# A change to a kernel

A Trainium2 kernel in raw Bass for eight cores. Each change is traced through the code before it is run; then its result is given, and at the end why.

## The inputs

From the reference program:

~~~python
D_MODEL = 1024
BATCH = 16
SEQ = 2048
DEPTH = 1
N_MEM = 256
D_CONV = D_MODEL
CONV_WIDTH = 3
FOX_HEAD_DIM = 128
FOX_HEADS = D_MODEL // FOX_HEAD_DIM
FOX_WIDTH = FOX_HEADS * FOX_HEAD_DIM
XA_HEADS = 4
XA_HEAD_DIM = D_MODEL // XA_HEADS
XA_WIDTH = XA_HEADS * XA_HEAD_DIM
D_FF = -(-8 * D_MODEL // (3 * 256)) * 256
Q_BLOCK = 128
EPS = 1e-6
IN_SPLITS = (D_CONV, D_CONV, D_CONV, FOX_WIDTH, FOX_WIDTH, FOX_WIDTH, XA_WIDTH,
             D_MODEL, D_MODEL, D_MODEL, FOX_HEADS)
IN_COLS = sum(IN_SPLITS)
def setup_inputs(seed: int = 0) -> dict:
    key = jax.random.key(seed)
    ks = jax.random.split(key, 24)
    f32 = jnp.float32
    nrm = lambda k, shape, fan: jax.random.normal(k, shape, f32) * fan ** -0.5
    gain = lambda k, shape: 1.0 + 0.02 * jax.random.normal(k, shape, f32)
    L = DEPTH
    return {
        "x": jax.random.normal(ks[0], (BATCH, SEQ, D_MODEL), f32),
        "mem": jax.random.normal(ks[1], (BATCH, N_MEM, D_MODEL), f32),
        "norm1_g": gain(ks[2], (L, D_MODEL)),
        "w_in": nrm(ks[3], (L, D_MODEL, IN_COLS), D_MODEL),
        "conv_w": nrm(ks[4], (L, CONV_WIDTH, D_CONV), CONV_WIDTH),
        "conv_b": 0.02 * jax.random.normal(ks[5], (L, D_CONV), f32),
        "fox_f_bias": 2.0 + 2.0 * jax.random.uniform(ks[6], (L, FOX_HEADS), f32),
        "fox_q_g": gain(ks[7], (L, FOX_HEAD_DIM)),
        "fox_k_g": gain(ks[8], (L, FOX_HEAD_DIM)),
        "mem_norm_g": gain(ks[9], (L, D_MODEL)),
        "w_mem_kv": nrm(ks[10], (L, D_MODEL, 2 * XA_WIDTH), D_MODEL),
        "xa_q_g": gain(ks[11], (L, XA_HEAD_DIM)),
        "xa_k_g": gain(ks[12], (L, XA_HEAD_DIM)),
        "w_br_conv": nrm(ks[13], (L, D_CONV, D_MODEL), D_CONV),
        "w_br_fox": nrm(ks[14], (L, FOX_WIDTH, D_MODEL), FOX_WIDTH),
        "w_br_xa": nrm(ks[15], (L, XA_WIDTH, D_MODEL), XA_WIDTH),
        "w_o": nrm(ks[16], (L, D_MODEL, D_MODEL), D_MODEL),
        "norm2_g": gain(ks[17], (L, D_MODEL)),
        "w_ffn_in": nrm(ks[18], (L, D_MODEL, 2 * D_FF), D_MODEL),
        "w_ffn_out": nrm(ks[19], (L, D_FF, D_MODEL), D_FF),
    }
~~~

## The kernel

This version passes the check below. Parts that the changes do not touch are left out, as marked.

~~~python
import math
from contextlib import ExitStack
import numpy as np
import concourse.bass as bass
import concourse.mybir as mybir
from concourse.bass_utils import run_bass_kernel_spmd
F32 = mybir.dt.float32
BF16 = mybir.dt.bfloat16
AF = mybir.ActivationFunctionType
ALU = mybir.AluOpType
N_CORES = 8
D = 1024
S = 2048
NB = 2
NT = S // 128
KC = D // 128
NMEM = 256
DFF = 2816
NF = DFF // 128
IN_COLS = 10248
OFF_CB, OFF_CC, OFF_CV, OFF_FQ, OFF_FK, OFF_FV, OFF_XQ, OFF_GA, OFF_GB, OFF_GC, OFF_FF = (
    0, 1024, 2048, 3072, 4096, 5120, 6144, 7168, 8192, 9216, 10240)
EPS = 1e-6
NEG = -30000.0
V_STEP = 130
V_END = 8 * NT * V_STEP
BOUNDARY_SHARE = 3.0
SCALE_FOX = 1.0 / math.sqrt(128.0)
SCALE_XA = 1.0 / 16.0
GATE_OFF = {"fox": OFF_GB, "conv": OFF_GA, "xa": OFF_GC}
FOX_BLOCKS = [(qb, j) for qb in range(4) for j in range(4 * qb + 4)]
class Engine:
    def __init__(self, e):
        self.e = e
        self.passed = {}
    def wait_ge(self, sem, value):
        if self.passed.get(id(sem), 0) < value:
            self.passed[id(sem)] = value
            self.e.wait_ge(sem, value)
def weave(main, side, every):
    out = []
    side = list(side)
    n = 0
    for chunk in main:
        out.append(chunk)
        n += 1
        if side and n % every == 0:
            out.append(side.pop(0))
    return out + side
def norm_front(i):
    return [("nsq", i), ("nln", i), ("nrs", i), ("xn", i)]
def turned_by_dma(i):
    which, b, t = i
    return which == "1" and b > 0 or which == "2" and t >= 8
def norm_back(i):
    return [("dtr", i)] if turned_by_dma(i) else [("tr", i), ("tre", i)]
def order_norm1(b):
    out = []
    for t in range(NT):
        loads_ = range(3) if t == 0 else range(t + 2, min(t + 3, NT))
        out.append([("xload", ("1", b, n)) for n in loads_] + norm_front(("1", b, t))
                   + (norm_back(("1", b, t - 1)) if t else []))
    out.append(norm_back(("1", b, NT - 1)))
    return out
def order_v(b):
    out = []
    for t in range(NT):
        out.append(([("vones", b)] if t == 0 else []) + [("mm", ("v", b, t, 0)), ("vev0", (b, t)), ("mm", ("v", b, t, 1)), ("vev1", (b, t)),
                    ("wf", (b, t))])
    return out
def order_first_head(b):
    units = [(which, T) for T in range(4) for which in (0, 1)]
    decay = {1: [("lfadd", b), ("lfexp", b), ("lfln", b)], 3: [("dz", b), ("dzev", b)],
             4: [("dc", b), ("dcev", b)], 5: [("de", b), ("deev", b), ("bias", b)]}
    out = []
    for u in range(len(units) + 1):
        chunk = []
        if u < len(units):
            k = ("kq", b, 0) + units[u]
            chunk += [("mm", k), ("sq", k)] + ([("kqn", k)] if units[u][0] == 0 else [])
        if u > 0:
            k = ("kq", b, 0) + units[u - 1]
            chunk += [("ss", k), ("rln", k), ("rs", k)] + ([("kqn", k)] if units[u - 1][0] == 1 else [])
        out.append(chunk + decay.get(u, []))
    return out
def fox_filler(b, h):
    out = []
    due = {}
    def add(key, behind):
        out.append([("part", key)])
        out.append([("mm", key)])
        for late, what in behind:
            due.setdefault(len(out) - 1 + late, []).extend(what)
    def unit(which, T):
        k = ("kq", b, h + 1, which, T)
        if which == 0:
            add(k, [(0, [("sq", k), ("kqn", k)]), (2, [("ss", k), ("rln", k), ("rs", k)])])
        else:
            add(k, [(0, [("sq", k)]), (2, [("ss", k), ("rln", k)]), (3, [("rs", k), ("kqn", k)])])
    for T in range(4):
        k = (b, h, T)
        if h < 7:
            unit(0, T)
        add(("cc",) + k, [(0, [("ccev", k)])])
        taps = [("tap2", k)], [("tap1", k)], [("tap0", k)]
        if h < 7:
            behind = [(1, taps[0]), (2, taps[1]), (3, taps[2])]
        else:
            behind = [(1, taps[0] + taps[1]), (2, taps[2])]
        add(("cv",) + k, [(0, [("uhead", k), ("umul", k)])] + behind)
        if h < 7:
            unit(1, T)
        add(("cb",) + k, [(0, [("yconv", k)])])
    for n in sorted(due):
        if n < len(out):
            out[n] = [s for s in due[n] if s[0] == "ss"] + out[n] + [s for s in due[n] if s[0] != "ss"]
        else:
            out.append(due[n])
    return out
def order_fox(b):
    seq = [(h, i) for h in range(8) for i in range(len(FOX_BLOCKS))]
    out = [[("qk", (b, 0, 0)), ("exp", (b, 0, 0)), ("qk", (b, 0, 1)), ("exp", (b, 0, 1))]]
    late = []
    for h in range(8):
        filler = fox_filler(b, h)
        share = [BOUNDARY_SHARE if j == 4 * qb + 3 else 1.0 for qb, j in FOX_BLOCKS]
        total, so_far, given = sum(share), 0.0, 0
        for i, (qb, j) in enumerate(FOX_BLOCKS):
            chunk = [("pv", (b, h, i))] + (late.pop(0) if late else [])
            if j == 4 * qb + 3:
                k = (b, h, qb)
                chunk += [("orec", k), ("onorm", k + (0,)), ("onorm", k + (1,))]
                late = [[("ytr", k), ("yfox", k)]]
            n = h * len(FOX_BLOCKS) + i + 2
            if n < len(seq):
                chunk += [("qk", (b,) + seq[n]), ("exp", (b,) + seq[n])]
            so_far += share[i]
            upto = round(len(filler) * so_far / total)
            for piece in filler[given:upto]:
                chunk += piece
            given = upto
            out.append(chunk)
    return out + late
def order_merge(b, name):
    out = []
    for f in range(KC):
        for T in range(4):
            k = (name, b, f, T)
            chunk = [("mm", ("gate",) + k), ("gsig", k), ("mm", ("proj",) + k), ("gmul", k)]
            if name != "fox":
                chunk.append(("madd", k))
            out.append(chunk)
    return out
def order_mem(b):
    out = [[("xload", ("m", b, 0)), ("xload", ("m", b, 1))], norm_front(("m", b, 0)),
           norm_front(("m", b, 1)) + norm_back(("m", b, 0)),
           norm_back(("m", b, 1))]
    for hx in range(4):
        k = [("mk", b, hx, c) for c in range(2)]
        out.append([("mm", k[0]), ("sq", k[0]), ("mm", k[1]), ("sq", k[1]), ("ss", ("mk", b, hx)),
                    ("rln", ("mk", b, hx)), ("rs", ("mk", b, hx)), ("kqn", k[0]), ("kqn", k[1])])
    for half in range(2):
        for mt in range(2):
            out.append([("mm", ("mv", b, half, mt)), ("mvev", (b, half, mt))])
    return out
def order_xa(b):
    seq = [(hx, T) for hx in range(4) for T in range(4)]
    out = []
    for n in range(len(seq) + 2):
        chunk = []
        if n < len(seq):
            hx, T = seq[n]
            for c in range(2):
                k = ("xq", b, hx, c, T)
                chunk += [("mm", k), ("sq", k)]
        if 0 <= n - 1 < len(seq):
            for mc in range(2):
                k = (b,) + seq[n - 1] + (mc,)
                chunk += [("xqk", k), ("xexp", k)]
        if n >= 2:
            k = (b,) + seq[n - 2]
            chunk += [("xl", k), ("xlln", k), ("xlrec", k)]
            for c in range(2):
                chunk += [("xpv", k + (c,)), ("yxa", k + (c,))]
        if n < len(seq):
            k = ("xq", b) + seq[n]
            chunk += [("ss", k), ("rln", k), ("rs", k)]
            chunk += [("kqn", ("xq", b, seq[n][0], c, seq[n][1])) for c in range(2)]
        out.append(chunk)
    return out
def order_wo(b):
    def mms(t):
        return [("mm", ("wo", b, t, 0)), ("mm", ("wo", b, t, 1))]
    def sums(t):
        i = ("2", b, t)
        return [("woadd", (b, t, 0)), ("woadd", (b, t, 1)), ("x1st", (b, t)), ("nsq", i), ("nln", i), ("nrs", i)]
    out = [mms(0) + mms(1) + sums(0)]
    for t in range(NT):
        chunk = []
        if t + 2 < NT:
            chunk += mms(t + 2)
        if t + 1 < NT:
            chunk += sums(t + 1)
        chunk.append(("xn", ("2", b, t)))
        if t + 5 < NT:
            chunk.append(("xload", ("2", b, t + 5)))
        if t:
            chunk += norm_back(("2", b, t - 1))
        out.append(chunk)
    out.append(norm_back(("2", b, NT - 1)))
    return out
def order_ffn_in(b, hb):
    out = []
    for f in range(NF):
        for T2 in range(2):
            k = (b, hb, f, T2)
            out.append([("mm", ("fg",) + k), ("silu", k), ("mm", ("fu",) + k), ("fmul", k)])
    return out
def order_ffn_out(b, hb):
    tiles = [(half, tl) for half in range(2) for tl in range(8)]
    out = [[("yload", (b, hb) + tiles[n]) for n in range(3)]]
    for n, tile in enumerate(tiles):
        k = (b, hb) + tile
        out.append(([("yload", (b, hb) + tiles[n + 3])] if n + 3 < len(tiles) else [])
                   + [("mm", ("fo",) + k), ("foadd", k), ("ost", k)])
    return out
def order_all():
    chunks = []
    for b in range(NB):
        if b == 0:
            n1 = order_norm1(0)
            v = order_v(0)
            chunks += n1[:3] + v[:1] + [[("cols", 0), ("colsev", 0)]] + weave(n1[3:], v[1:], 1)
        else:
            chunks += order_v(b)
        chunks += order_first_head(b) + order_fox(b)
        chunks += order_merge(b, "fox") + weave(order_merge(b, "conv"), order_mem(b), 2)
        chunks += order_xa(b) + [[("xload", ("2", b, t)) for t in range(5)]] + order_merge(b, "xa")
        wo = order_wo(b)
        chunks += wo[:10] + weave(order_ffn_in(b, 0), wo[10:], 5)
        rest = order_ffn_out(b, 0) + order_ffn_in(b, 1) + order_ffn_out(b, 1)
        chunks += weave(rest, order_norm1(b + 1), 4) if b + 1 < NB else rest
    return [step for chunk in chunks for step in chunk]
def build_program():
    nc = bass.Bass("TRN2", target_bir_lowering=False)
    def din(name, shape):
        return nc.dram_tensor(name, shape, F32, kind="ExternalInput").ap()
    x_d = din("x", [NB * S, D])
    mem_d = din("mem", [NB * NMEM, D])
    n1g_d = din("norm1_g", [1, D])
    w_in = din("w_in", [D, IN_COLS])
    conv_w_d = din("conv_w", [3, D])
    conv_b_d = din("conv_b", [1, D])
    fbias_d = din("fox_f_bias", [1, 8])
    fqg_d = din("fox_q_g", [1, 128])
    fkg_d = din("fox_k_g", [1, 128])
    mng_d = din("mem_norm_g", [1, D])
    wmkv = din("w_mem_kv", [D, 2 * D])
    xqg_d = din("xa_q_g", [1, 256])
    xkg_d = din("xa_k_g", [1, 256])
    wbr = {"conv": din("w_br_conv", [D, D]), "fox": din("w_br_fox", [D, D]), "xa": din("w_br_xa", [D, D])}
    wo_d = din("w_o", [D, D])
    n2g_d = din("norm2_g", [1, D])
    wfi = din("w_ffn_in", [D, 2 * DFF])
    wfo = din("w_ffn_out", [DFF, D])
    c_ident = din("c_ident", [128, 128])
    c_utri = din("c_utri", [128, 128])
    c_mjj = din("c_mjj", [128, 128])
    c_mjji = din("c_mjji", [128, 128])
    c_mneg = din("c_mneg", [128, 128])
    out_d = nc.dram_tensor("out", [NB * S, D], F32, kind="ExternalOutput").ap()
    steps = order_all()
    nth = {}
    per_kind = {}
    for step in steps:
        per_kind[step[0]] = per_kind.get(step[0], 0) + 1
        nth[step] = per_kind[step[0]]
    def stationary_chunks(kind, b, rest, p, src, c0):
        return {(kind, b) + rest + (p,): (8, src[:, c0 + p * 256:c0 + (p + 1) * 256])}
    chunks = {}
    for b in range(NB):
        for half in range(2):
            for kh in range(2):
                rows_, cols_ = slice(kh * 512, (kh + 1) * 512), slice(half * 512, (half + 1) * 512)
                chunks[("v", b, half, kh)] = (4, w_in[rows_, OFF_FV + half * 512:OFF_FV + (half + 1) * 512])
                chunks[("wo", b, half, kh)] = (4, wo_d[rows_, cols_])
                chunks[("mv", b, half, kh)] = (4, wmkv[rows_, D + half * 512:D + (half + 1) * 512])
            for hb in range(2):
                for kh in range(6):
                    chunks[("fo", b, hb, half, kh)] = (4 if kh < 5 else 2, wfo[kh * 512:min((kh + 1) * 512, DFF), cols_])
        for p in range(4):
            for kind, src, c0 in (("k", w_in, OFF_FK), ("q", w_in, OFF_FQ), ("cc", w_in, OFF_CC), ("cv", w_in, OFF_CV),
                                  ("cb", w_in, OFF_CB), ("mk", wmkv, 0), ("xq", w_in, OFF_XQ)):
                chunks.update(stationary_chunks(kind, b, (), p, src, c0))
            for name in ("fox", "conv", "xa"):
                chunks.update(stationary_chunks("gate", b, (name,), p, w_in, GATE_OFF[name]))
                chunks.update(stationary_chunks("proj", b, (name,), p, wbr[name], 0))
        for hb in range(2):
            for p in range(NF // 2):
                chunks.update(stationary_chunks("fg", b, (hb,), p, wfi, 0))
                chunks.update(stationary_chunks("fu", b, (hb,), p, wfi, DFF))
    def chunks_of(k):
        what = k[0]
        if what in ("v", "wo", "mv"):
            b, half = (k[1], k[2]) if what == "mv" else (k[1], k[3])
            return [(what, b, half, kh) for kh in range(2)]
        if what == "fo":
            return [k[:4] + (kh,) for kh in range(6)]
        if what == "kq":
            _, b, h, which, T = k
            return [("kq"[which], b, h // 2)]
        if what in ("xq", "mk"):
            return [k[:3]]
        if what in ("gate", "proj"):
            _, name, b, f, T = k
            return [(what, b, name, f // 2)]
        if what in ("fg", "fu"):
            return [k[:3] + (k[3] // 2,)]
        return [(what, k[1], k[2] // 2)]
    opens, closes = {}, {}
    for n, (kind, k) in enumerate(steps):
        if kind in ("part", "mm"):
            for c in chunks_of(k):
                opens.setdefault(c, n)
                closes[c] = n
    loads = sorted(opens, key=lambda c: (opens[c], chunks_of(steps[opens[c]][1]).index(c)))
    W_PLACES = [("B", i) for i in range(6)], [("U", i) for i in range(4)], [("Z", i) for i in range(5)]
    w_place, w_value, w_free = {}, {}, {}
    w_count, held = {}, {}
    for c in loads:
        what, b = c[0], c[1]
        if c == ("k", b, 0) and b:
            for place_ in W_PLACES[1]:
                held[place_] = (steps.index(("mm", ("fu", b - 1, 1, NF - 1, 1))), None)
        if c == ("fg", b, 0, 0):
            for place_ in W_PLACES[2]:
                held[place_] = (steps.index(("mm", ("proj", "xa", b, 7, 3))), None)
        allowed = (W_PLACES[1] if what in ("k", "q") else W_PLACES[0] + W_PLACES[2]
                   if what in ("fg", "fu", "fo") or what == "v" and b else W_PLACES[0])
        p = min(allowed, key=lambda x: held.get(x, (-1, None))[0])
        w_free[c] = held.get(p)
        assert w_free[c] is None or w_free[c][0] < opens[c]
        w_place[c] = p
        held[p] = (closes[c], c)
        w_count[p] = w_count.get(p, 0) + 16
        w_value[c] = w_count[p]
    place, before = {}, {}
    users = {}
    def take(step, ring, at, freed_by):
        place[step] = at
        before[step] = users.get((ring, at))
        users[(ring, at)] = freed_by
    turn = {}
    def next_of(name, of):
        turn[name] = turn.get(name, -1) + 1
        return of[turn[name] % len(of)]
    TR = 7
    mm_frees = {"v": lambda k: ("vev0", k[1:3]) if k[3] == 0 else ("vev1", k[1:3]),
                "kq": lambda k: ("kqn", k), "mk": lambda k: ("kqn", k), "xq": lambda k: ("kqn", k),
                "gate": lambda k: ("gsig", k[1:]), "proj": lambda k: ("gmul", k[1:]),
                "mv": lambda k: ("mvev", k[1:]), "cc": lambda k: ("ccev", k[1:]), "cv": lambda k: ("umul", k[1:]),
                "cb": lambda k: ("yconv", k[1:]), "wo": lambda k: ("woadd", k[1:]),
                "fg": lambda k: ("silu", k[1:]), "fu": lambda k: ("fmul", k[1:]), "fo": lambda k: ("foadd", k[1:])}
    G_RING = ("G", (5, 6, 7))
    mm_ring = {"kq": G_RING, "cc": G_RING, "cv": G_RING, "cb": G_RING, "mk": ("mk", (4, 5)), "mv": ("mk", (4, 5)),
               "wo": ("wo", (3, 4, 5, 6)), "fg": ("F", (0, 1, 2)), "fu": ("F", (0, 1, 2))}
    XA_RING = ("X", (4, 5, 6, 7))
    begun = set()
    for step in steps:
        kind, k = step
        if kind in ("part", "mm"):
            if k not in begun:
                take(("mm", k), "bank", next_of(*mm_ring.get(k[0], ("P", (0, 1, 2, 3)))), mm_frees[k[0]](k))
                begun.add(k)
        elif kind == "ss":
            ring = {"kq": ("S", (0, 1, 2)), "mk": ("mss", (6,)), "xq": XA_RING}[k[0]]
            take(step, "bank", next_of(*ring), ("rln", k))
        elif kind == "tr":
            take(step, "bank", TR, ("tre", k))
        elif kind == "wf" and k[1] == 0:
            take(step, "bank", 4, ("lfadd", k[0]))
        elif kind in ("dz", "dc", "de"):
            take(step, "bank", {"dz": 3, "dc": 3, "de": 4}[kind], (kind + "ev", k))
        elif kind == "cols":
            take(step, "bank", 5, ("colsev", 0))
        elif kind == "qk":
            take(step, "bank", next_of("S", (0, 1, 2)), ("exp", k))
        elif kind == "xqk":
            take(step, "bank", next_of(*XA_RING), ("xexp", k))
        elif kind == "xpv":
            take(step, "bank", next_of(*XA_RING), ("yxa", k))
        elif kind == "xl":
            take(step, "bank", next_of(*XA_RING), ("xlln", k))
        elif kind == "pv" and FOX_BLOCKS[k[2]][1] == 0:
            qb = FOX_BLOCKS[k[2]][0]
            take(step, "bank", 3, ("onorm", (k[0], k[1], qb, 0)))
            take(("pv2", k), "bank", 4, ("onorm", (k[0], k[1], qb, 1)))
        elif kind == "ytr":
            take(step, "bank", next_of("S", (0, 1, 2)), ("yfox", k))
        elif kind == "xload":
            if k[0] == "2":
                take(step, "xt", next_of("xt5", range(5)), ("x1st", k[1:]))
            else:
                take(step, "xt", next_of("xt3", range(3)), ("xn", k))
        elif kind == "yload":
            take(step, "yt", next_of("yt", (0, 1, 2, 3)), ("ost", k))
        elif kind == "nsq":
            take(step, "st", next_of("st", (0, 1, 2, 3)), ("xn", k))
        elif kind == "xn":
            take(step, "xnb", next_of("xnb", (0, 1)), ("dtr" if turned_by_dma(k) else "tr", k))
        elif kind == "sq":
            end = ("ss", k[:-1]) if k[0] == "mk" else ("ss", (k[0], k[1], k[2], k[4])) if k[0] == "xq" else ("ss", k)
            take(step, "sq", next_of("sq", (0, 1)), end)
        elif kind == "rln":
            end = k if k[0] == "kq" else k[:3] + (1,) + k[3:]
            if k[0] != "kq" or k[3] == 1:
                take(step, "tmp", next_of("tmp01", (0, 1)), ("kqn", end))
        elif kind == "xlln":
            take(step, "tmp", next_of("tmp23", (2, 3)), ("yxa", k + (1,)))
        elif kind == "lfadd":
            take(step, "tmp", 5, ("bias", k))
        elif kind == "orec":
            take(step, "tmp", next_of("tmp45", (4, 5)), ("ytr", k))
        elif kind == "gsig":
            take(step, "tmp", next_of("tmpg", (2, 3, 4, 5)), ("gmul", k) if k[0] == "fox" else ("madd", k))
        elif kind == "ccev":
            take(step, "tmp", 2, ("umul", k))
# ... lines 428 to 446 left out
    for step in steps:
        kind, k = step
        if kind in ("xload", "x1st"):
            s = place[step if kind == "xload" else ("xload", ("2",) + k)]
            xt_count[s] += 16
            xt_value[step] = (s, xt_count[s])
# ... lines 453 to 460 left out
    with ExitStack() as es:
        def sb(name, shape, dt):
            return es.enter_context(nc.sbuf_tensor(name, shape, dt))
        def ps(name, shape, dt):
            return es.enter_context(nc.psum_tensor(name, shape, dt))
        def semaphore(name):
            return es.enter_context(nc.semaphore(name))
        sem = {kind: semaphore("s_" + kind) for kind in per_kind if kind not in ("part", "xload", "yload", "x1st", "ost", "dtr")}
        s_dtr = [semaphore(f"dtr{i}") for i in range(2)]
        s_w = {p: semaphore(f"dw{p[0]}{p[1]}") for ps_ in W_PLACES for p in ps_}
        s_x = [semaphore(f"dx{i}") for i in range(5)]
        s_y = [semaphore(f"dy{i}") for i in range(4)]
        s_gt, s_wf = semaphore("dgt"), semaphore("dwf")
        s_consta, s_constb = semaphore("dconstA"), semaphore("dconstB")
        s_rawcols = semaphore("s_rawcols")
        s_ones, s_ident = semaphore("s_ones"), semaphore("s_ident")
        def at(kind, what):
            return sem[kind], nth[(kind, what)]
        def transposed(i):
            if turned_by_dma(i):
                s, value = dtr_value[i]
                return s_dtr[s], value
            return at("tre", i)
        regions = [sb("R0", [128, 16384], BF16), sb("R1", [128, 16384], BF16)]
        fm = [r[:].rearrange("p (a b) -> p a b", a=KC) for r in regions]
        VYC = sb("VYC", [128, V_END + 16384], BF16)
# ... lines 487 to 490 left out
        W = sb("W", [128, 6 * 2048], BF16)
# ... lines 492 to 495 left out
        pbs = [sb(f"pb{i}", [128, 512], BF16) for i in range(4)]
        sqs = [sb(f"sq{i}", [128, 512], BF16) for i in range(2)]
        us = [sb(f"u{i}", [128, 514], F32) for i in range(2)]
        sts = [sb(f"st{i}", [128, 4], F32) for i in range(4)]
# ... lines 500 to 525 left out
        def H(b):
            return fm[b % 2]
        def G(b):
            return fm[(b + 1) % 2]
        def V_tile(h, j):
            c0 = (h * NT + j) * V_STEP
            return VYC[:, c0:c0 + 129]
        def o_block(q):
            return bank[3 + q // 2][:, (q % 2) * 129:(q % 2 + 1) * 129]
        def o_pair(half):
            return bank[3 + half][:, 0:258].rearrange("p (a b) -> p a b", b=129)
        def yfox_tile(h):
            c0 = (h - 1) * NT * V_STEP
            return Q0[:] if h == 0 else VYC[:, c0:c0 + 2048]
        def yq_tile(k):
            t = tmps[place[("orec", k)]]
            return t[:, 0:256].bitcast(BF16), t[:, 256:260]
        def chunk_tile(c):
            where, i = w_place[c]
            if where == "B":
                flat = W[:, i * 2048:(i + 1) * 2048]
            elif where == "U":
                flat = regions[(c[1] + 1) % 2][:, 8192 + i * 2048:8192 + (i + 1) * 2048]
            else:
                flat = VYC[:, 22528 + i * 2048:22528 + (i + 1) * 2048]
            return flat.rearrange("p (a b) -> p a b", a=4 if c[0] in ("v", "wo", "mv", "fo") else 8)
        def col(i):
            return cols[:, i:i + 1]
        def kq_tile(b, which, h):
            s = 2 * (h % 2) + which
            return regions[(b + 1) % 2][:, s * 2048:(s + 1) * 2048]
        def key_scales(h, T):
            return key_scale[:, (h % 2) * NT + T * 4:(h % 2) * NT + T * 4 + 4]
        def xq_tile(hx):
            c0 = 8192 + (hx % 2) * 4096
            return VYC[:, c0:c0 + 4096].rearrange("p (a b) -> p a b", a=2)
        def tcols(T):
            return slice(T * 512, (T + 1) * 512)
        def norm_dst(i):
            which, b, t = i
            return (memT_v if which == "m" else H(b))[:, :, t * 128:(t + 1) * 128]
        def rms_tile(step):
            return tmps[place[step]]
        def slot_of_norm(i):
            return sts[place[("nsq", i)]]
        def tmp_of(kind, k):
            return tmps[place[(kind, k)]]
# ... lines 573 to 577 left out
        def sync_program(e):
# ... lines 579 to 581 left out
            for step in steps:
                kind, k = step
                if kind == "xload":
                    which, b, t = k
                    if gain_no[(which, b)] > n_gain:
# ... lines 587 to 609 left out
                elif kind == "dtr":
# ... lines 611 to 614 left out
                    else:
                        e.wait_ge(*at("mm", ("gate", "xa", b, 7, 3)))
                    s, value = dtr_value[k]
                    nc.sync.dma_start_transpose(out=norm_dst(k), in_=xnbs[place[("xn", k)]][:]).then_inc(s_dtr[s], 16)
# ... lines 619 to 646 left out
        def pool_program(e):
            e = Engine(e)
            for n, c in enumerate(loads):
                kcn, src = chunks[c]
                if w_free[c]:
                    e.wait_ge(*at(*steps[w_free[c][0]]))
# ... lines 653 to 660 left out
        N_CONSTB = 16 * 11
        def tensor_program(e):
            e = Engine(e)
            def group(out, pairs, s):
                n = len(pairs)
                for i, (l, r) in enumerate(pairs):
                    m = nc.tensor.matmul(out, lhsT=l, rhs=r, start=(i == 0), stop=(i == n - 1))
                m.then_inc(s, 1)
            def operands(k):
# ... lines 670 to 681 left out
                if what == "fo":
                    _, b, hb, half, tl = k
                    return [(aT_v[:, f, tl * 128:(tl + 1) * 128], ws[f // 4][:, f % 4, :], cs[f // 4])
                            for f in range(NF)]
                if what == "mk":
                    _, b, hx, c = k
                    return [(ws[0][:, kc, c * 128:(c + 1) * 128], memT_v[:, kc, :], cs[0]) for kc in range(KC)]
                if what in ("fg", "fu"):
# ... lines 690 to 693 left out
                if what == "kq":
                    _, b, f, which, T = k
                elif what == "xq":
                    _, b, hx, f, T = k
                elif what in ("gate", "proj"):
                    _, name, b, f, T = k
                else:
                    _, b, f, T = k
                if what != "proj":
                    src = [H(b)[:, kc, tcols(T)] for kc in range(KC)]
                elif name == "fox":
                    src = [yfox_tile(kc)[:, tcols(T)] for kc in range(KC)]
                else:
# ... lines 707 to 709 left out
            for step in steps:
                kind, k = step
                free = before.get(step)
                if kind in ("ss", "tr", "wf", "dz", "dc", "de", "cols", "qk", "xqk", "xpv", "xl", "pv", "ytr") and free:
                    e.wait_ge(*at(*free))
                if kind in ("part", "mm"):
                    what = k[0]
                    out = bank[place[("mm", k)]]
                    if what == "mk":
                        out = out[:, 0:NMEM]
                    pairs = operands(k)
                    first = done_of.get(k, 0)
                    end = len(pairs) // 2 if kind == "part" else len(pairs)
                    done_of[k] = end
                    if first == 0:
# ... lines 725 to 729 left out
                        elif what == "proj":
                            _, name, b, f, T = k
                            if name == "fox":
                                e.wait_ge(*at("yfox", (b, 7, T)))
                            elif name == "conv":
                                e.wait_ge(*at("yconv", (b, 7, T)))
                            else:
                                e.wait_ge(*at("yxa", (b, 3, T, 1)))
                        elif what in ("mk", "mv"):
                            e.wait_ge(*transposed(("m", k[1], 1)))
                        elif what == "wo":
                            e.wait_ge(*at("madd", ("xa", k[1], 7, k[2] // 4)))
                        elif what in ("fg", "fu"):
                            e.wait_ge(*transposed(("2", k[1], k[2] * 8 + k[4] * 4 + 3)))
                        elif what == "fo":
                            e.wait_ge(*at("fmul", (k[1], k[2], NF - 1, k[4] // 4)))
                    for i in range(first, end):
                        l, r, c = pairs[i]
                        e.wait_ge(s_w[w_place[c]], w_value[c])
                        m = nc.tensor.matmul(out, lhsT=l, rhs=r, start=(i == 0), stop=(i == len(pairs) - 1))
                    if kind == "mm":
                        m.then_inc(sem["mm"], 1)
                elif kind == "ss":
                    if k[0] == "kq":
                        tiles, n = [("sq", k)], 512
                    elif k[0] == "mk":
                        tiles, n = [("sq", k + (c,)) for c in range(2)], NMEM
                    else:
                        tiles, n = [("sq", k[:3] + (c,) + k[3:]) for c in range(2)], 512
                    e.wait_ge(s_ones, 2)
                    for tile in tiles:
                        e.wait_ge(*at(*tile))
                    if k[0] == "kq" and k[3] == 0:
                        for i in range(4):
                            m = nc.tensor.matmul(bank[place[step]][:, i:i + 1],
                                                 lhsT=sqs[place[tiles[0]]][:, i * 128:(i + 1) * 128],
                                                 rhs=ones_bf[:, 0:1], start=True, stop=True)
                        m.then_inc(sem["ss"], 1)
                        continue
                    group(bank[place[step]][:, 0:n], [(ones_bf[:], sqs[place[tile]][:, 0:n]) for tile in tiles],
                          sem["ss"])
                elif kind == "tr":
                    e.wait_ge(s_ident, 1)
# ... lines 773 to 800 left out
                elif kind == "qk":
# ... lines 802 to 805 left out
                    s = bank[place[step]]
                    e.wait_ge(*at("kqn", ("kq", b, h, 0, j // 4)))
                    e.wait_ge(*at("kqn", ("kq", b, h, 1, qb)))
                    m = nc.tensor.matmul(s[:, c0:512], lhsT=kq_tile(b, 0, h)[:, j * 128:(j + 1) * 128],
                                         rhs=kq_tile(b, 1, h)[:, qb * 512 + c0:(qb + 1) * 512], start=True, stop=(r < 0))
# ... lines 811 to 835 left out
                elif kind == "xqk":
                    b, hx, T, mc = k
                    e.wait_ge(*at("kqn", ("mk", b, hx, 1)))
                    e.wait_ge(*at("kqn", ("xq", b, hx, 1, T)))
                    group(bank[place[step]], [(xa_kT[:, 2 * hx + c, mc * 128:(mc + 1) * 128],
                                               xq_tile(hx)[:, c, tcols(T)]) for c in range(2)], sem["xqk"])
                elif kind == "xl":
                    b, hx, T = k
                    e.wait_ge(*at("xexp", k + (1,)))
                    group(bank[place[step]], [(ones_bf[:], pbs[place[("xexp", k + (mc,))]][:]) for mc in range(2)],
                          sem["xl"])
                elif kind == "xpv":
                    b, hx, T, c = k
                    f = 2 * hx + c
                    e.wait_ge(*at("mvev", (b, 1, 1)))
                    e.wait_ge(*at("xexp", (b, hx, T, 1)))
                    group(bank[place[step]], [(xa_V[:, mc, f * 128:(f + 1) * 128],
                                               pbs[place[("xexp", (b, hx, T, mc))]][:]) for mc in range(2)],
                          sem["xpv"])
        def scalar_program(e):
# ... lines 856 to 867 left out
            for step in steps:
                kind, k = step
                free = before.get(step)
                if kind == "nsq":
                    st = slot_of_norm(k)
                    s, value = xt_value[("xload", k)]
                    if k[0] == "2":
                        e.wait_ge(*at("woadd", k[1:] + (1,)))
# ... lines 876 to 892 left out
                elif kind == "tre":
                    which, b, t = k
                    e.wait_ge(*at("tr", k))
                    if which == "2":
                        e.wait_ge(*at("mm", ("gate", "xa", b, 7, 3)))
                    elif which == "m":
                        e.wait_ge(*at("mm", ("proj", "fox", b, 7, 3)))
                    act(out=norm_dst(k), in_=bank_tr[:], func=AF.Copy).then_inc(sem["tre"], 1)
                elif kind == "vev0":
# ... lines 902 to 915 left out
                elif kind == "dzev":
                    e.wait_ge(*at("dz", k))
                    act(out=tmp_of("lfadd", k)[:, 128:256], in_=bank[3][:, 0:128], func=AF.Copy).then_inc(
                        sem["dzev"], 1)
                elif kind == "sq":
                    n = NMEM if k[0] == "mk" else 512
                    e.wait_ge(*at("mm", k))
                    if free:
                        e.wait_ge(*at(*free))
                    act(out=sqs[place[step]][:, 0:n], in_=bank[place[("mm", k)]][:, 0:n], func=AF.Square).then_inc(
                        sem["sq"], 1)
                elif kind == "rln":
                    n = NMEM if k[0] == "mk" else 512
                    e.wait_ge(*at("ss", k))
                    if free:
                        e.wait_ge(*at(*free))
                    if k[0] == "kq" and k[3] == 0:
                        _, b, h, _, T = k
                        if h >= 2 or b:
                            e.wait_ge(*at("exp", (b, h - 2, 39) if h >= 2 else (b - 1, h + 6, 39)))
                        act(out=key_scales(h, T), in_=bank[place[("ss", k)]][:, 0:4], func=AF.Ln, scale=1.0 / 128,
                            bias=EPS).then_inc(sem["rln"], 1)
                        continue
                    act(out=tmps[place[step]][:, 0:n], in_=bank[place[("ss", k)]][:, 0:n], func=AF.Ln,
                        scale=1.0 / 128 if k[0] == "kq" else 1.0 / 256, bias=EPS).then_inc(sem["rln"], 1)
                elif kind == "rs":
                    n = NMEM if k[0] == "mk" else 512
                    e.wait_ge(*at("rln", k))
                    if k[0] == "kq" and k[3] == 0:
                        t = key_scales(k[2], k[4])
                        act(out=t, in_=t, func=AF.Exp, scale=-0.5).then_inc(sem["rs"], 1)
                        continue
                    t = tmp_of("rln", k)
                    act(out=t[:, 0:n], in_=t[:, 0:n], func=AF.Exp, scale=-0.5).then_inc(sem["rs"], 1)
                elif kind == "exp":
                    b, h, i = k
# ... lines 952 to 954 left out
                    e.wait_ge(*at("qk", k))
                    e.wait_ge(*at("rs", ("kq", b, h, 0, j // 4)))
                    if free:
                        e.wait_ge(*at(*free))
# ... lines 959 to 1000 left out
        def vector_program(e):
# ... lines 1002 to 1006 left out
            for step in steps:
                kind, k = step
                free = before.get(step)
                if kind == "xn":
                    which, b, t = k
                    s, value = xt_value[("xload", k)]
                    e.wait_ge(s_gt, 16 * gain_no[(which, b)])
                    e.wait_ge(*at("nrs", k))
# ... lines 1015 to 1033 left out
                    nc.vector.tensor_copy(out=v_out[:, t, 4:8, 0:128], in_=bank[place[("mm", ("v", b, t, 1))]].rearrange(
                        "p (h c) -> p h c", h=4)).then_inc(sem["vev1"], 1)
# ... lines 1036 to 1060 left out
                elif kind == "bias":
# ... lines 1062 to 1072 left out
                    m.then_inc(sem["bias"], 1)
                elif kind == "kqn":
                    what = k[0]
                    e.wait_ge(*at("colsev", 0))
                    if what == "kq":
                        _, b, h, which, T = k
                        r = ("rln", k)
                        dst, g, n = kq_tile(b, which, h)[:, tcols(T)], col(38), 512
                        if h >= 2:
                            e.wait_ge(*at("qk", (b, h - 2, 39)))
                        elif b:
                            e.wait_ge(*at("mm", ("fu", b - 1, 1, NF - 1, 1)))
                    elif what == "mk":
                        _, b, hx, c = k
                        r = ("rln", k[:3])
                        dst, g, n = xa_kT[:, 2 * hx + c, :], col(36 + c), NMEM
                        e.wait_ge(*at("mm", ("proj", "fox", b, 7, 3)))
                    else:
                        _, b, hx, c, T = k
                        r = ("rln", ("xq", b, hx, T))
                        dst, g, n = xq_tile(hx)[:, c, tcols(T)], col(34 + c), 512
                        if hx >= 2:
                            e.wait_ge(*at("xqk", (b, hx - 2, 3, 1)))
                        else:
                            e.wait_ge(*at("mm", ("proj", "fox", b, 7, 3)))
                    if what == "kq" and which == 0:
                        e.wait_ge(*at("mm", k))
                        e.wait_ge(*at("sq", k))
                        nc.vector.tensor_copy(out=dst, in_=bank[place[("mm", k)]]).then_inc(sem["kqn"], 1)
                        continue
                    e.wait_ge(sem["rs"], nth[("rs", r[1])])
                    nc.vector.scalar_tensor_tensor(out=dst, in0=bank[place[("mm", k)]][:, 0:n], scalar=g,
                                                   in1=tmps[place[r]][:, 0:n], op0=ALU.mult, op1=ALU.mult).then_inc(
                        sem["kqn"], 1)
                elif kind == "orec":
                    b, h, qb = k
# ... lines 1109 to 1130 left out
                elif kind == "gmul":
# ... lines 1132 to 1135 left out
                    e.wait_ge(*at("mm", ("proj",) + k))
                    if name == "fox":
                        e.wait_ge(*at("qk", (b, 7, 39)))
                        e.wait_ge(*at("mm", ("kq", b, 7, 1, 3)))
                    dst = G(b)[:, f, tcols(T)] if name == "fox" else sg[:]
                    nc.vector.tensor_tensor(out=dst, in0=pr, in1=sg[:], op=ALU.mult).then_inc(sem["gmul"], 1)
                elif kind == "madd":
                    name, b, f, T = k
                    m = G(b)[:, f, tcols(T)]
                    e.wait_ge(*at("gmul", k))
                    if name == "xa":
                        e.wait_ge(*at("madd", ("conv", b, f, T)))
                    nc.vector.tensor_tensor(out=m, in0=tmp_of("gsig", k)[:], in1=m, op=ALU.add).then_inc(
                        sem["madd"], 1)
# ... lines 1150 to 1166 left out
                    nc.vector.tensor_tensor(out=us[T % 2][:, 2:514], in0=bank[place[("mm", ("cv",) + k)]],
                                            in1=tmp_of("ccev", k)[:], op=ALU.mult).then_inc(sem["umul"], 1)
# ... lines 1169 to 1189 left out
                    nc.vector.tensor_tensor(out=yc_v[:, f, tcols(T)], in0=bank[place[("mm", ("cb",) + k)]],
                                            in1=tmp_of("tap2", k)[:], op=ALU.mult).then_inc(sem["yconv"], 1)
                elif kind == "yxa":
                    b, hx, T, c = k
                    e.wait_ge(*at("xlrec", k[:3]))
                    e.wait_ge(*at("xpv", k))
                    e.wait_ge(*at("mm", ("proj", "conv", b, 7, 3)))
                    nc.vector.tensor_tensor(out=yc_v[:, 2 * hx + c, tcols(T)], in0=bank[place[("xpv", k)]],
                                            in1=tmp_of("xlln", k[:3])[:], op=ALU.mult).then_inc(sem["yxa"], 1)
                elif kind == "woadd":
                    b, t, half = k
                    s, value = xt_value[("xload", ("2", b, t))]
                    e.wait_ge(s_x[s], value)
                    e.wait_ge(*at("mm", ("wo",) + k))
                    x = xts[s][:, half * 512:(half + 1) * 512]
                    nc.vector.tensor_tensor(out=x, in0=bank[place[("mm", ("wo",) + k)]], in1=x, op=ALU.add).then_inc(
                        sem["woadd"], 1)
                elif kind == "fmul":
# ... lines 1208 to 1212 left out
                    else:
                        e.wait_ge(*at("mm", ("proj", "xa", b, 7, 3)))
                    nc.vector.tensor_tensor(out=aT_v[:, f, T2 * 512:(T2 + 1) * 512],
                                            in0=bank[place[("mm", ("fu",) + k)]], in1=tmp_of("silu", k)[:],
# ... lines 1217 to 1222 left out
                    nc.vector.tensor_tensor(out=x, in0=bank[place[("mm", ("fo",) + k)]], in1=x, op=ALU.add).then_inc(
                        sem["foadd"], 1)
        with nc.Block() as block:
            @block.sync
            def _(e):
                sync_program(e)
            @block.scalar
            def _(e):
                scalar_program(e)
            @block.vector
            def _(e):
                vector_program(e)
            @block.tensor
            def _(e):
                tensor_program(e)
            @block.gpsimd
            def _(e):
                pool_program(e)
    return nc
_NC_CACHE = {}
def _consts():
    ident = np.eye(128, dtype=np.float32)
    s = np.arange(128)
    utri = (s[:, None] <= s[None, :]).astype(np.float32)
    j = s // 8
    h = s % 8
    same_h = h[:, None] == h[None, :]
    mjj = (same_h & (j[:, None] < j[None, :])).astype(np.float32)
    mjji = (same_h & (j[:, None] <= j[None, :])).astype(np.float32)
    mneg = np.where(s[:, None] > s[None, :], NEG, 0.0).astype(np.float32)
    return {"c_ident": ident, "c_utri": utri, "c_mjj": mjj, "c_mjji": mjji, "c_mneg": mneg}
def kernel(**inputs):
# ... lines 1255 to 1282 left out
    for c in range(N_CORES):
        m = dict(shared)
        m["x"] = np.ascontiguousarray(x[NB * c:NB * (c + 1)].reshape(NB * S, D))
        m["mem"] = np.ascontiguousarray(mem[NB * c:NB * (c + 1)].reshape(NB * NMEM, D))
        in_maps.append(m)
    res = run_bass_kernel_spmd(nc, in_maps, core_ids=list(range(N_CORES)))
    out = np.concatenate([np.asarray(r["out"]).reshape(NB, S, D) for r in res.results], axis=0)
    return out.astype(np.float32)
~~~

## The check

Each version is built for the chip and then run in the instruction-level simulator with its race detector on. The run must end, and the outputs must be finite and agree with the reference within bounds. A version can fail by a data race, a semaphore race, a deadlock, NaN or inf, wrong values, a read of memory that it has not written, or a refusal by the build. The simulator fills memory that was never written with NaN and refuses most reads of bytes that still belong to an earlier tile.

## Change 1, to the kernel above

~~~diff
--- before.py
+++ after.py
@@ -152,27 +152,29 @@
             out.append(chunk)
     return out
 def order_mem(b):
-    out = [[("xload", ("m", b, 0)), ("xload", ("m", b, 1))], norm_front(("m", b, 0)),
-           norm_front(("m", b, 1)) + norm_back(("m", b, 0)),
-           norm_back(("m", b, 1))]
+    i = [("m", b, t) for t in range(2)]
+    out = [norm_front(i[0]), norm_front(i[1]), norm_back(i[0]), norm_back(i[1])]
     for hx in range(4):
         k = [("mk", b, hx, c) for c in range(2)]
-        out.append([("mm", k[0]), ("sq", k[0]), ("mm", k[1]), ("sq", k[1]), ("ss", ("mk", b, hx)),
-                    ("rln", ("mk", b, hx)), ("rs", ("mk", b, hx)), ("kqn", k[0]), ("kqn", k[1])])
+        out.append([("mm", k[0]), ("sq", k[0]), ("mm", k[1]), ("sq", k[1])])
+        out.append([("ss", ("mk", b, hx)), ("rln", ("mk", b, hx)), ("rs", ("mk", b, hx)),
+                    ("kqn", k[0]), ("kqn", k[1])])
     for half in range(2):
         for mt in range(2):
             out.append([("mm", ("mv", b, half, mt)), ("mvev", (b, half, mt))])
     return out
+def xq_products(b, hx, T):
+    return [step for c in range(2) for step in (("mm", ("xq", b, hx, c, T)), ("sq", ("xq", b, hx, c, T)))]
+def xq_norm(b, hx, T):
+    k = ("xq", b, hx, T)
+    return [("ss", k), ("rln", k), ("rs", k)] + [("kqn", ("xq", b, hx, c, T)) for c in range(2)]
 def order_xa(b):
     seq = [(hx, T) for hx in range(4) for T in range(4)]
     out = []
-    for n in range(len(seq) + 2):
+    for n in range(1, len(seq) + 2):
         chunk = []
         if n < len(seq):
-            hx, T = seq[n]
-            for c in range(2):
-                k = ("xq", b, hx, c, T)
-                chunk += [("mm", k), ("sq", k)]
+            chunk += xq_products(b, *seq[n])
         if 0 <= n - 1 < len(seq):
             for mc in range(2):
                 k = (b,) + seq[n - 1] + (mc,)
@@ -183,9 +185,7 @@
             for c in range(2):
                 chunk += [("xpv", k + (c,)), ("yxa", k + (c,))]
         if n < len(seq):
-            k = ("xq", b) + seq[n]
-            chunk += [("ss", k), ("rln", k), ("rs", k)]
-            chunk += [("kqn", ("xq", b, seq[n][0], c, seq[n][1])) for c in range(2)]
+            chunk += xq_norm(b, *seq[n])
         out.append(chunk)
     return out
 def order_wo(b):
@@ -234,8 +234,13 @@
         else:
             chunks += order_v(b)
         chunks += order_first_head(b) + order_fox(b)
-        chunks += order_merge(b, "fox") + weave(order_merge(b, "conv"), order_mem(b), 2)
-        chunks += order_xa(b) + [[("xload", ("2", b, t)) for t in range(5)]] + order_merge(b, "xa")
+        merge = order_merge(b, "fox")
+        chunks += merge[:28] + [[("xload", ("m", b, 0)), ("xload", ("m", b, 1))]] + merge[28:]
+        merge = order_merge(b, "conv")
+        chunks += weave(merge[:26], order_mem(b), 1) + weave(merge[26:], [xq_products(b, 0, 0), xq_norm(b, 0, 0)], 2)
+        xa, merge = order_xa(b), order_merge(b, "xa")
+        chunks += xa[:-2] + merge[:1] + xa[-2:-1] + merge[1:2] + xa[-1:]
+        chunks += [[("xload", ("2", b, t)) for t in range(5)]] + merge[2:]
         wo = order_wo(b)
         chunks += wo[:10] + weave(order_ffn_in(b, 0), wo[10:], 5)
         rest = order_ffn_out(b, 0) + order_ffn_in(b, 1) + order_ffn_out(b, 1)
~~~

### Trace

1. The diff, hunk by hunk.
 - `order_mem`: drops its two `xload` steps; both `norm_front` parts now come before both `norm_back` parts (st, xnb, bank 7); each `mk` head becomes two chunks (banks 4, 5, 6, sq, tmp 0/1).
 - New `xq_products` and `xq_norm`: they produce the same steps as the old inline code (P ring banks 0..3, sq, X ring 4..7, tmp 0/1).
 - `order_xa`: starts at n=1, so unit (0,0) is no longer produced there; the last lines call `xq_norm`.
 - `order_all`: the mem loads go after fox chunk 27; `order_mem` is woven at every 1 into conv chunks 0..25; unit (0,0) is woven at every 2 into conv chunks 26..31; the last two xa chunks are mixed with the first two xa merge chunks; the "2" loads follow those.

2. Is every step still produced exactly once? The mem loads now appear once, in `order_all`. Unit (0,0) appears as the side list of the second weave, and units 1..15 in `order_xa`. `for n in range(1, len(seq) + 2)` yields n=1..17, so 17 chunks. n=1 handles `xqk` of seq[0], and n=2 handles `xl` and `xpv` of seq[0]. Nothing is lost or doubled, and `nth` stays one-to-one.

3. Could the early mem loads overwrite a live xt slot? `take(step, "xt", next_of("xt3", range(3)), ("xn", k))` keys the slot on "xt", so the two loads inherit the `xn` of the last norm1 loads as their predecessors, long before the fox merge. The "2" loads still come after both `xn` steps of m. The sync lines that wait on this and that reload the gain are left out; the computed predecessors are earlier in the order, so no cycle arises here.

4. Does the new mem order close on its rings? xnb has two entries: xn m0 takes one, xn m1 the other, and both are read by `tr` afterwards. Bank 7: tr m1's predecessor is `tre` m0, earlier in the order since `norm_back(i[0])` holds tr and tre. sq: head hx takes both sq tiles; the next head's `sq` comes after the `ss` chunk of this one. Banks 4, 5: for heads 1 to 3 the predecessors are the `kqn` steps of the previous head, earlier as well. The woven conv chunks use P banks 0..3 and tmps 2..5, so they take none of these. `order_mem` has 4 + 8 + 4 = 16 chunks, fewer than 26, so all of it is placed before chunk 26.

5. Weight places: at conv chunk 28, the open chunks are gate p=3, proj p=3 and xq p=0. During mem, gate, proj and one `mk` or two `mv` are open, with brief overlap at the changes. Six B places cover this, so the assertion `w_free[c][0] < opens[c]` is not threatened.

6. The xa tail: `xa[:-2]` holds n=1..15, and n=15 issues `yxa` for seq[13] = (3,1). Merge chunk 0 needs `at("yxa", (b, 3, 0, 1))` = seq[12], issued at n=14; merge chunk 1 needs (3,1), issued at n=15. Chunk `xa[-1]` (seq[15]) comes before merge[2], which needs seq[14] from n=16. These waits point backwards. The tmps 2 and 3 shared by `xlln` and `gsig` are tracked under the same key "tmp"; each `madd` is inside its own chunk.

7. Now the second weave: `weave(merge[26:], [xq_products(b, 0, 0), xq_norm(b, 0, 0)], 2)`. `order_merge` gives 8*4 = 32 chunks, so the main list is chunks 26..31. `n` counts from 0: after 26 (n=1) nothing; after 27 (n=2) `xq_products`; after 28 (n=3) nothing; after 29 (n=4) `xq_norm`; then 30, 31. The order is 26, 27, products, 28, 29, norm, 30, 31.

8. Which banks do these take? `xq` is not in `mm_ring`, so it falls to `("P", (0, 1, 2, 3))`, the same ring as `gate` and `proj`. Let the turn before the products be such that xq c=0 gets bank p. Then, counting modulo 4:
 - mm xq (0, c=0, T=0): p
 - mm xq (0, c=1, T=0): p+1
 - gate 28: p+2
 - proj 28: p+3
 - gate 29: p again
 - proj 29: p+1 again

9. Who frees bank p for gate 29? `mm_frees` has `"xq": lambda k: ("kqn", k)`, so `before[("mm", gate 29)]` is `("kqn", ("xq", b, 0, 0, 0))`. Before the change, the `kqn` steps of a unit came in the same chunk as its products, with no other P user between them. Here chunks 28 and 29 ask for four banks with two held.

10. What does that `kqn` need? The vector code runs `e.wait_ge(sem["rs"], nth[("rs", r[1])])` for the xq unit. `rs` waits on `rln`, and `rln` runs `e.wait_ge(*at("ss", k))`. `ss` is a tensor step, emitted in `xq_norm`, after gate 29 and proj 29 in the step list. The tensor program walks the list in order, so `ss` cannot be reached while gate 29 waits.

11. Does gate 29's matmul really wait on `before`? The first wait list names `ss`, `tr`, `qk` and so on but not `mm`; the waits for an `mm`, other than those for its weights, lie under `if first == 0:`, whose first lines are left out. `free = before.get(step)` is computed for every step, and `take(("mm", k), "bank", ...)` exists to fill it, so the wait on bank reuse belongs there. If it were absent, gate 29 would overwrite an xq product not yet read by `kqn`; but then many P-ring reuses in the passing code would be unordered against their readers too. The wait is taken as present.

12. Can another engine break the ring? Scalar: `sq` of xq c=0 and c=1 run, then `gsig` 28, then `gsig` 29 waits for gate 29; `rln` xq follows it. Vector: `gmul` and `madd` 28 finish, `gmul` 29 waits for proj 29; `kqn` follows. Tensor: gate 29 waits for `kqn` xq c=0. No queue can pass its head, and the cycle is gate 29 → kqn → rs → rln → ss → gate 29.

13. Weighing: the mem moves, weight places and xa tail close. The cycle in steps 8 to 12 depends only on list positions modulo 4, so it occurs on every schedule, first in batch 0. The forecast is a deadlock with the tensor queue held at the gate of conv chunk 29.

Verdict before the run: it deadlocks (chance of passing: 3 in 100).

### Result

The version deadlocked.

~~~text
DeadlockException: Deadlock detected!
simulate(): machine quiescent with 5 timeline(s) still parked — deadlock:
  Core 0: PE waits for DVE, DVE waits for ACT, ACT waits for PE.
  Core 0: PE is stuck at I-16029 (EventSemaphore, just before kernel.py:754): s_kqn (Sem114) is 72 and must be >= 73. DVE I-7371 (TensorScalarPtr, kernel.py:1109) would add 1, but comes 6 instructions after I-7365, where DVE is stuck; 135 more instructions would add to it.
  Core 0: DVE is stuck at I-7365 (EventSemaphore, just before kernel.py:1146): s_gsig (Sem142) is 61 and must be >= 62. ACT I-2559 (Activation, kernel.py:970) would add 1, but comes 2 instructions after I-2557, where ACT is stuck; 130 more instructions would add to it.
  Core 0: ACT is stuck at I-2557 (EventSemaphore, just before kernel.py:970): s_mm (Sem107) is 328 and must be >= 329. PE I-16037 (Matmult, kernel.py:754) would add 1, but comes 8 instructions after I-16029, where PE is stuck; 1007 more instructions would add to it.
  Core 0: PL is stuck at I-29635 (EventSemaphore, just before kernel.py:658): s_mm (Sem107) is 328 and must be >= 333. PE I-16037 (Matmult, kernel.py:754) would add 1, but comes 8 instructions after I-16029, where PE is stuck; 1007 more instructions would add to it.
  Core 0: SP is stuck at I-103 (EventSemaphore, just before kernel.py:608): s_xpv (Sem151) is 0 and must be >= 32. PE I-16146 (Matmult, kernel.py:672) would add 1, but comes 117 instructions after I-16029, where PE is stuck; 63 more instructions would add to it.
~~~

## Trying a fix

Steps 8 to 12 found it. s_kqn >= 73 is the first xq kqn after 64 kq and 8 mk ones; s_gsig >= 62 and s_mm >= 329 are conv chunk 29's gate. At most one merge chunk may separate products from norm, so the second weave's interval becomes 1.

~~~diff
--- before.py
+++ after.py
@@ -238,5 +238,5 @@
         chunks += merge[:28] + [[("xload", ("m", b, 0)), ("xload", ("m", b, 1))]] + merge[28:]
         merge = order_merge(b, "conv")
-        chunks += weave(merge[:26], order_mem(b), 1) + weave(merge[26:], [xq_products(b, 0, 0), xq_norm(b, 0, 0)], 2)
+        chunks += weave(merge[:26], order_mem(b), 1) + weave(merge[26:], [xq_products(b, 0, 0), xq_norm(b, 0, 0)], 1)
         xa, merge = order_xa(b), order_merge(b, "xa")
         chunks += xa[:-2] + merge[:1] + xa[-2:-1] + merge[1:2] + xa[-1:]
~~~

The order becomes 26, products, 27, norm, 28. Products and chunk 27 fill the four P banks; gate 28 then waits for a kqn whose ss is already behind it. The xq weights open one chunk earlier, with six B places against three open chunks. In the xa tail every unit keeps its norm in its own chunk. What remains is a race in later steps, resting on left-out lines, that the deadlock hid. Chance of passing: 88 in 100.

The patched version passed the check.

The pass confirms that interval 1 removes the cycle, and no second fault showed; the patched version was not run on a chip. It cures the fault: `kqn` is now queued before gate 28, the first to reuse the bank. It gives up one of the two merge chunks between products and norm. Joining both lists into one side chunk should serve too, without that overlap. The early mem loads, `mk` split and xa tail stay, though no run tested them alone.

## Why change 1 failed

The rule comes from the code: ring turns are fixed by list order, and the tensor, scalar and vector programs walk that list. So neither the release of a bank nor a step that it needs may be queued behind the bank's next taker or behind a step that waits for that taker. In the original kernel a unit's products and norm shared one `order_xa` chunk, with no other P taker between. A chip would hang too: the Trainium skill's hang guide lists unsatisfiable semaphore waits as a cause.

The trace in hindsight. The cause named was the real one. Steps 7 to 10 decided it, and they hold. The "now" in step 1 misleads: the old list too put both `norm_front` parts before both `norm_back` parts, and only the split into chunks is new there.

Step 12 gives "`gmul` 29 waits for proj 29", which a printed line supports, but the message parks DVE at the `gsig` count; that wait is in left-out lines. The reported cycle therefore runs through `gsig`, while the trace's runs through `ss`; both contain the same gate 29 wait.

Step 11 rested on a left-out wait for `mm` bank reuse; the PE stop on `s_kqn` confirms it. The patched version keeps the early mem loads, mem order and xa tail, and its pass shows no fault in the parts that steps 3 to 6 cover.

To carry over. When a list reorder separates a product from the step that frees its PSUM bank, count the ring's other takers in between. If they exceed the ring size minus the banks held (here four against two; in the repair two against two), one of them waits on a release that comes later in the list. That is a deadlock where the release, or a step that it needs, is queued behind this taker or behind a step that waits for it, as `ss` and `kqn` were here.
